# A change to a kernel

A Trainium2 kernel in raw Bass. Each change is traced through the code before it is run; then its result is given, and at the end why.

## The inputs

From the reference program:

~~~python
D_MODEL = 1024
BATCH = 1
SEQ = 512
DEPTH = 1
CHUNK = 64
MEM_LEN = 256
EPS = 1e-6
S5_WIDTH = D_MODEL // 2
S5_GROUP_DIM = 16
S5_GROUPS = S5_WIDTH // S5_GROUP_DIM
S5_STATE = 64
SGU_WIDTH = D_MODEL // 2
SGU_GROUPS = 4
SGU_GROUP_DIM = SGU_WIDTH // SGU_GROUPS
SGU_BLOCK = 2 * CHUNK
XA_HEADS = 4
XA_HEAD_DIM = 128
XA_WIDTH = XA_HEADS * XA_HEAD_DIM
N_BRANCHES = 3
D_FF = -(-8 * D_MODEL // (3 * 256)) * 256
SPLITS = (S5_WIDTH, S5_WIDTH + SGU_WIDTH, S5_WIDTH + 2 * SGU_WIDTH,
          S5_WIDTH + 2 * SGU_WIDTH + XA_WIDTH)
IN_WIDTH = S5_WIDTH + 2 * SGU_WIDTH + XA_WIDTH + N_BRANCHES * D_MODEL
kernel_name = "hybrid_s5_gmlp_memxattn_block"
~~~

The reference program's inputs, by name, type and shape:

~~~text
x: float32 [1, 512, 1024]
mem: float32 [1, 256, 1024]
g_mix: float32 [1, 1024]
w_in: float32 [1, 1024, 5120]
b_gate: float32 [1, 3072]
a_re: float32 [1, 32, 64]
a_im: float32 [1, 32, 64]
log_dt: float32 [1, 32]
bm_re: float32 [1, 32, 64, 16]
bm_im: float32 [1, 32, 64, 16]
cm_re: float32 [1, 32, 16, 64]
cm_im: float32 [1, 32, 16, 64]
d_skip: float32 [1, 512]
w_glu: float32 [1, 512, 512]
b_glu: float32 [1, 512]
g_sgu: float32 [1, 512]
beta_sgu: float32 [1, 512]
w_s: float32 [1, 4, 128, 128]
b_s: float32 [1, 4, 128]
g_mem: float32 [1, 1024]
w_kv: float32 [1, 1024, 1024]
w_a_out: float32 [1, 512, 1024]
w_b_out: float32 [1, 512, 1024]
w_c_out: float32 [1, 512, 1024]
w_out: float32 [1, 1024, 1024]
g_ffn: float32 [1, 1024]
w_gate: float32 [1, 1024, 2816]
w_up: float32 [1, 1024, 2816]
w_down: float32 [1, 2816, 1024]
g_final: float32 [1024]
~~~

## The kernel

This version passes the check below. Parts that the changes do not touch are left out, as marked.

~~~python
from contextlib import ExitStack
import concourse.bass as bass
import numpy as np
from concourse import mybir
P = 128
D = 1024
T = 512
M = 256
KD = D // P
WB = 512
KB = WB // P
FF = 2816
KF = FF // P
HEADS = 4
EPS = 1e-6
SCALE = 128.0 ** -0.5
TILE = 1024
# ... lines 18 to 30 left out
T_FF = T_WO + KD
T_DN = T_FF + 4 * (KF // 2)
TILES = T_DN + KF
WARM_UP = 10
RAW = 2
NS = 2
C_GMIX, C_GMEM, C_GFFN, C_GFIN = 0, 8, 16, 24
C_BGATE = 32
C_BGLU = C_BGATE + 24
C_ID = C_BGLU + 4
# ... lines 41 to 43 left out
C_BIM = C_BRE + 256
C_CRE = C_BIM + 256
C_CIM = C_CRE + 256
C_D = C_CIM + 256
N_SMALL = C_D + 16
TWO_PI = 2 * np.pi
ROUNDER = 12582912.0
PI_HI = 6.28125
PI_MID = float(np.float32(round((TWO_PI - PI_HI) * 2 ** 20) / 2 ** 20))
# ... lines 53 to 59 stand in the diff
    ALU = mybir.AluOpType
    AX = mybir.AxisListType.X
    ds = bass.ds
    with ExitStack() as ctx:
        def sem(name):
            return ctx.enter_context(nc.semaphore(name))
        base = (nc.sbuf_base + 63) // 64 * 64
        def at(name, off, shape, dt=F):
            return nc.alloc_sbuf_tensor_at(name, shape, dt, offset=off)
# ... lines 69 to 71 left out
        o_x = o_lo + NS * 4096
        o_h = o_x + 16384
        o_a = o_h + 32768
# ... lines 75 to 79 left out
        o_g = o_f + 8192
        o_uc = o_g + 6144
        o_s = o_uc + 8192
        o_d = o_s + (N_SMALL * 4 + 63) // 64 * 64
        raw = at("raw", o_raw, [P, RAW, TILE])
        w_hi = at("w_hi", o_hi, [P, NS, TILE], R)
        w_lo = at("w_lo", o_lo, [P, NS, TILE], R)
        xT = at("xT", o_x, [P, KD, T])
        bpow = [at(f"bpow{i}", o_x + 4096 * i, [P, L, BLOCKS, 16]) for i in range(2)]
# ... lines 89 to 97 stand in the diff
        memf = at("memf", o_a, [P, KD, M])
        qT = at("qT", o_a, [P, HEADS, T])
        kT = at("kT", o_a + 8192, [P, HEADS, M])
        vM = at("vM", o_a + 12288, [P, 2, WB])
        mgf = at("mgf", o_a, [P, KD, T])
        vtok = at("vtok", o_b, [P, 4, WB])
        mtok = at("mtok", o_b, [P, 2, D])
        ug = at("ug", o_b + 8192, [P, KB, T])
# ... lines 106 to 112 left out
        ca = [[at(f"ca{j}_{i}", o + 2560 * i, [P, ROUND, L + 1, CH]) for i in range(2)]
              for j, o in enumerate((o_b + 8192, o_u))]
# ... lines 115 to 133 left out
        act_hi = at("act_hi", o_a, [P, KF, T], R)
        act_lo = at("act_lo", o_a + KF * T * 4, [P, KF, T], R)
        assert o_a + 2 * KF * T * 4 == o_e
        xtok = at("xtok", o_e, [P, 4, D])
# ... lines 138 to 142 left out
        std = at("std", o_e + 10240, [P, T])
# ... lines 144 to 155 left out
        small = at("small", o_s, [P, N_SMALL])
        s5p = at("s5p", o_d, [P, 20, BLOCKS])
        o_d2 = o_d + 1280
        ones = at("ones", o_d2, [P, P])
        rstd = at("rstd", o_d2 + 512, [P, T])
        o_d3 = o_d2 + 2560
        (eps, hbias, tstd, trstd, mtstd, mtrstd, tssq) = (
            at(n, o_d3 + 128 * i, shape) for i, (n, shape) in enumerate((
                ("eps", [P, 1]), ("hbias", [P, 28]), ("tstd", [P, 4]), ("trstd", [P, 4]),
                ("mtstd", [P, 2]), ("mtrstd", [P, 2]), ("tssq", [P, 6]))))
        assert o_d3 + 128 * 7 <= nc.sbuf_usable_end, o_d3 + 128 * 7 - nc.sbuf_usable_end
        (stats, mv, vrs, vstd, smx, snm, ssum, srec) = (
            at(n, o_s + (4 * C_BRE + 63) // 64 * 64 + 128 * i, shape) for i, (n, shape) in enumerate((
                ("stats", [P, 4, 6]), ("mv", [P, 4, 2]), ("vrs", [P, 4]), ("vstd", [P, 4]),
                ("smx", [P, 16]), ("snm", [P, 16]), ("ssum", [P, 16]), ("srec", [P, 16]))))
        bank = [ctx.enter_context(nc.psum_tensor(f"bank{i}", [P, T], F)) for i in range(8)]
        ident = small[:, C_ID:C_ID + P]
        def fv(t):
            return t.bitcast(F)
        def flat(ap):
            return ap.rearrange("p a b -> p (a b)")
        def sems(names):
            return [sem(n) for n in names.split()]
        raw_loaded = [sem(f"raw_loaded{i}") for i in range(RAW)]
        first_loaded = [sem(f"first_loaded{i}") for i in range(4)]
        w_rounded, w_ready, w_half, first_rounded = sems("w_rounded w_ready w_half first_rounded")
        w_used = sem("w_used")
        x_loaded = [sem(f"x_loaded{i}") for i in range(4)]
        vec_loaded, small_loaded, mem_loaded, sgu_loaded, last_loaded = sems(
# ... lines 185 to 187 left out
        consts, wst_masked, warm_set, hbias_ready = sems("consts wst_masked warm_set hbias_ready")
        dve_step = sem("dve_step")
        norms = {n: dict(zip(("sq", "sum", "ssq", "std", "hi", "lo"),
                             sems(" ".join(f"{n}_{k}" for k in ("sq", "sum", "ssq", "std", "hi", "lo")))))
                 for n in ("x", "m", "f")}
        tok_sq, tok_std, diag_x, diag_m, wide_x, wide_m, rstd_ready, mrstd_ready = sems(
            "tok_sq tok_std diag_x diag_m wide_x wide_m rstd_ready mrstd_ready")
        za_taken, zv_taken, zq_taken, k_taken, v_taken, zu_scaled, zu_ready = sems(
            "za_taken zv_taken zq_taken k_taken v_taken zu_scaled zu_ready")
        var_ready, vstd_ready, vln_ready = sems("var_ready vstd_ready vln_ready")
        sgu_done, sgu_taken, yb_f, yb_hi_s, yb_lo_s = sems("sgu_done sgu_taken yb_f yb_hi_s yb_lo_s")
        sc_done, mx_ready, exp_done, p_ready = sems("sc_done mx_ready exp_done p_ready")
        pt_done, pt_act, pt_dve, pv_done, o_hi_s, o_lo_s = sems("pt_done pt_act pt_dve pv_done o_hi_s o_lo_s")
        dt_ready, ang_ready, trig_ready = sems("dt_ready ang_ready trig_ready")
        j1_g, j1_th, j1_merge = sems("j1_g j1_th j1_merge")
        uc_ready, pow_ready, pads_ready, ba_ready, ca_ready = sems("uc_ready pow_ready pads_ready ba_ready ca_ready")
        gt_done, gt_ready, toep_ready, vin_done, st_ready, y_done, y_taken = sems(
            "gt_done gt_ready toep_ready vin_done st_ready y_done y_taken")
        ya_hi_s, ya_lo_s, glu_th, y2_f, y2_hi_s, y2_lo_s = sems("ya_hi_s ya_lo_s glu_th y2_f y2_hi_s y2_lo_s")
# ... lines 207 to 220 stand in the diff
        SCORE_BANK, PT_BANK = (0, 2, 0, 0), (2, 2, 0, 2)
# ... lines 222 to 228 stand in the diff
                self.eng, self.s, self.base, self.n = eng, s, 0, 0
            def go(self, ins):
                ins.then_inc(self.s, 1)
                self.n += 1
            def wait(self):
                self.eng.wait_ge(self.s, self.base + self.n)
            def link(self, ins):
                self.go(ins)
                self.wait()
# ... lines 238 to 245 left out
        def _(sp):
            def load_weights(s, t, tile):
                sp.dma_start(raw[:, s, :], tile).then_inc(raw_loaded[s], 16)
            def load_x(i):
                sp.dma_start(xT[:, 2 * i:2 * i + 2, :], xt_d[:, 2 * i:2 * i + 2, :]).then_inc(x_loaded[i], 16)
            def load_first(t, j):
                c = slice(j * TILE // 2, (j + 1) * TILE // 2)
                sp.dma_start(raw[:, t, c], w_d[t, :, c]).then_inc(first_loaded[2 * t + j], 16)
            def next_weights(t):
                sp.wait_ge(w_ready, t + 1 - RAW)
                load_weights(t % RAW, t, w_d[t, :, :])
            sp.dma_start(small[:, 0:C_BRE], small_d[:, 0:C_BRE]).then_inc(vec_loaded, 16)
# ... lines 258 to 266 left out
            for t in range(4):
                sp.dma_start(xtok[:, t, :], xtok_d[:, t, :]).then_inc(xtok_loaded[t], 16)
            next_weights(3)
            sp.dma_start(small[:, C_BRE:N_SMALL], small_d[:, C_BRE:N_SMALL]).then_inc(small_loaded, 16)
            next_weights(4)
            sp.dma_start(memf[:, :, :], mem_d).then_inc(mem_loaded, 16)
            sp.dma_start(mtok[:, :, :], mtok_d).then_inc(mtok_loaded, 16)
            next_weights(5)
            sp.dma_start(sgu[:, :, :], sgu_d).then_inc(sgu_loaded, 16)
            for t in range(6, T_WO):
                next_weights(t)
                if t == T_J2 - 2:
                    sp.wait_ge(ba_ready, ROUNDS)
                    sp.wait_ge(ca_ready, ROUNDS)
                    for i in range(4):
                        load_x(i)
            with nc.sync.Fori(T_WO // RAW, TILES // RAW - 1) as i:
                for s in range(RAW):
                    sp.wait_ge(w_ready, i * RAW + (s + 1 - RAW))
                    load_weights(s, i * RAW + s, w_d[ds(i * RAW + s, 1), :, :].rearrange("a p n -> p (a n)"))
# ... lines 287 to 301 stand in the diff
            nc.gpsimd.memset(eps[:, :], EPS).then_inc(consts, 1)
            def low_weights(s, t, rounded=None):
                pool.wait_ge(w_rounded, t - 1 if rounded is None else rounded)
                nc.gpsimd.tensor_tensor(w_lo[:, s, :], raw[:, s, :], fv(w_hi[:, s, :]),
                                        ALU.subtract).then_inc(w_ready, 1)
            def low_half(s, j):
                c = slice(j * TILE // 2, (j + 1) * TILE // 2)
                return nc.gpsimd.tensor_tensor(w_lo[:, s, c], raw[:, s, c], fv(w_hi[:, s, c]), ALU.subtract)
            def low_weights_in_halves(s, t):
                pool.wait_ge(w_rounded, t - 1)
                for j, done in enumerate((w_half, w_ready)):
                    low_half(s, j).then_inc(done, 1)
            for t in range(NS):
                for j, done in enumerate((w_half, w_ready)):
# ... lines 316 to 321 left out
            nc.gpsimd.affine_select(out=wst, in_=wst, pattern=[[0, 4], [1, P]], compare_op=ALU.is_ge,
                                    fill=0.0, base=0, channel_multiplier=-1).then_inc(wst_masked, 1)
            for t in range(T_QK + 4, T_J1):
                low_weights_in_halves(t % NS, t)
            with nc.gpsimd.Fori(T_J1 // NS, TILES // NS - 1) as i:
                for s in range(NS):
                    low_weights(s, i * NS + s)
            pool.wait_ge(w_rounded, TILES - 3)
# ... lines 330 to 352 stand in the diff
                slot = t % NS
                act.wait_ge(raw_loaded[slot], 16 * (per // 2) * m + 16 * (t // 2))
                act.wait_ge(w_used, per * m + (t + 1 - NS))
                nc.scalar.activation(w_hi[:, slot, :], raw[:, slot, :], ACT.Copy).then_inc(w_rounded, 1)
            def round_first(t, j):
                c = slice(j * TILE // 2, (j + 1) * TILE // 2)
                act.wait_ge(first_loaded[2 * t + j], 16)
                nc.scalar.activation(w_hi[:, t, c], raw[:, t, c], ACT.Copy).then_inc(first_rounded, 1)
            def root(out, src):
                return nc.scalar.activation(out, src, ACT.Sqrt, bias=eps[:, 0:1], scale=1.0 / D)
            def round_tile(s, dst, src, gain, k):
                nc.scalar.activation(dst[:, k, :], src[:, k, :], ACT.Copy,
                                     scale=small[:, gain + k:gain + k + 1]).then_inc(s["hi"], 1)
            def round_x(i):
                act.wait_ge(x_loaded[i], 16)
                for k in (2 * i, 2 * i + 1):
                    round_tile(norms["x"], h_hi, xT, C_GMIX, k)
            def token_square(x, t, col):
                nc.scalar.activation(x[:, t, :], x[:, t, :], ACT.Square, accum_out=tssq[:, col:col + 1]
                                     ).then_inc(tok_sq, 1)
            act.wait_ge(consts, 1)
            nc.scalar.activation(tstd[:, 0:1], ones[:, 0:1], ACT.Exp)
            act.wait_ge(vec_loaded, 16)
            nc.scalar.activation(s5p[:, 0, :], small[:, C_LDT:C_LDT + 16], ACT.Exp).then_inc(dt_ready, 1)
# ... lines 377 to 395 left out
            root(tstd[:, :], tssq[:, 0:4]).then_inc(tok_std, 1)
            round_weights(T_ZV)
            act.wait_ge(mem_loaded, 16)
            for k in range(KD):
                round_tile(norms["m"], m_hi, memf, C_GMEM, k)
# ... lines 401 to 405 left out
            root(mtstd[:, :], tssq[:, 4:6]).then_inc(tok_std, 1)
            def chunked(q):
                for j in range(L):
                    src = uT[32 * q:32 * q + 32, :, :].rearrange("p m (c j) -> p m c j", j=L)
                    dst = uc[32 * j:32 * j + 32, :, :].rearrange("p (m q) c -> p m q c", q=ROUND)
                    nc.scalar.activation(dst[:, :, q, :], src[:, :, :, j], ACT.Copy).then_inc(uc_ready, 1)
# ... lines 412 to 419 left out
            act.wait_ge(w_used, T_ZV + 4)
            for c in range(4):
                nc.scalar.activation(vtok[:, c, :], bank[4 + c][:, :], ACT.Gelu_apprx_tanh,
                                     scale=trstd[:, c:c + 1]).then_inc(zv_taken, 1)
# ... lines 424 to 426 left out
            nc.scalar.activation(vstd[:, :], mv[:, :, 1], ACT.Sqrt, bias=eps[:, 0:1]).then_inc(vstd_ready, 1)
# ... lines 428 to 431 left out
            def softmax_exp(h):
                for tt in range(4):
# ... lines 434 to 438 left out
                    nc.scalar.activation(prob[:, i % 8, :], bank[b][:, (tt % 2) * M:(tt % 2 + 1) * M], ACT.Exp,
                                         bias=snm[:, i:i + 1], scale=SCALE, accum_out=ssum[:, i:i + 1]
# ... lines 441 to 444 left out
            def take_pt(h):
# ... lines 446 to 448 left out
                nc.scalar.activation(pT[:, h % 2, 0, :], bank[PT_BANK[h]][:, :], ACT.Copy).then_inc(pt_act, 1)
            def round_o(h):
                act.wait_ge(pv_done, h + 1)
                nc.scalar.activation(o_hiT[:, h, :], bank[4 + h % 2][:, :], ACT.Copy).then_inc(o_hi_s, 1)
            def round_yb(g):
                act.wait_ge(yb_f, g + 1)
                nc.scalar.activation(yb_hi[:, g, :], ug[:, g, :], ACT.Copy).then_inc(yb_hi_s, 1)
# ... lines 456 to 481 left out
            nc.scalar.mul(hbias[:, :], small[:, C_BGATE:C_BGATE + 28], 0.5).then_inc(hbias_ready, 1)
# ... lines 483 to 498 left out
            def spread_c(m):
                if m >= 2:
                    act.wait_ge(y_done, m - 1)
                for i, c0 in enumerate((C_CRE, C_CIM)):
                    for g in range(2):
                        pr, ch = slice(64 * g, 64 * g + 64), slice(16 * g, 16 * g + 16)
                        first = small[pr, c0:c0 + 256].rearrange("p (b h) -> p b h", h=16)[:, 4 * m:4 * m + 4, :]
# ... lines 506 to 543 left out
            def round_merged(g):
                act.wait_ge(j2_m, g + 1)
                nc.scalar.activation(mg_hi[:, g, :], mf[:, g % 2, :], ACT.Copy).then_inc(j2_hi, 1)
            def glu(t):
                act.wait_ge(w_used, T_GLU + t + 1)
# ... lines 549 to 552 left out
                for c in (2 * t, 2 * t + 1):
                    act.wait_ge(y2_f, c + 1)
                    nc.scalar.activation(y2_hi[:, c, :], y2f[:, c % 2, :], ACT.Copy).then_inc(y2_hi_s, 1)
# ... lines 556 to 562 left out
            for c in range(KB):
                nc.scalar.activation(ya_hi[:, c, :], yaf[:, c, :], ACT.Copy).then_inc(ya_hi_s, 1)
# ... lines 565 to 589 left out
            s = norms["f"]
            for k in range(KD):
                round_weights(T_WO + k + 2)
                act.wait_ge(x1_ready, k + 5)
                round_tile(s, h_hi, xT, C_GFFN, k)
                act.wait_ge(s["sum"], max(k, 1))
                nc.scalar.activation(sq[:, k % 2, :], xT[:, k, :], ACT.Square).then_inc(s["sq"], 1)
            round_weights(T_FF + 2)
            act.wait_ge(s["ssq"], 1)
            root(std[:, :], bank[4][:, :]).then_inc(s["std"], 1)
            with nc.scalar.Fori(0, KF // 2) as i:
                def round_hidden(n):
                    act.wait_ge(ff_act, 2 * i + (n + 1))
                    nc.scalar.activation(act_hi[:, ds(2 * i + n, 1), :], actf[:, n:n + 1, :], ACT.Copy
# ... lines 604 to 610 left out
                round_weights(T_FF + 5, i, 4)
                round_hidden(1)
                round_weights(T_FF + 6, i, 4)
            with nc.scalar.Fori(0, KF // 2 - 3) as i:
                for j in range(2):
                    round_weights(T_DN + 3 + j, i, 2)
            round_weights(T_DN + KF - 3)
            act.wait_ge(last_loaded, 16)
# ... lines 619 to 650 stand in the diff
            steps = Steps(dve, dve_step)
            go, link = steps.go, steps.link
            def tt(out, a, b, op):
                return V.tensor_tensor(out, a, b, op)
            def low_tile(s, hi, lo, src, gain, k):
                dve.wait_ge(s["hi"], k + 1)
                V.scalar_tensor_tensor(lo[:, k, :], src[:, k, :], small[:, gain + k:gain + k + 1], fv(hi[:, k, :]),
                                       ALU.mult, ALU.subtract).then_inc(s["lo"], 1)
# ... lines 659 to 661 left out
            are, aim = small[:, C_ARE:C_ARE + 16], small[:, C_AIM:C_AIM + 16]
# ... lines 663 to 667 left out
            link(tt(TH, aim, DT, ALU.mult))
            link(V.tensor_scalar(T0, TH, 1.0 / TWO_PI, ROUNDER, ALU.mult, ALU.add))
            link(V.tensor_scalar(T1, T0, ROUNDER, None, ALU.subtract))
            link(V.scalar_tensor_tensor(T0, T1, -PI_HI, TH, ALU.mult, ALU.add))
            link(V.scalar_tensor_tensor(T2, T1, -PI_MID, T0, ALU.mult, ALU.add))
            link(V.scalar_tensor_tensor(T0, T1, -PI_LO, T2, ALU.mult, ALU.add))
            link(V.tensor_scalar(RR, T0, SIN_MAX, -SIN_MAX, ALU.min, ALU.max))
            link(V.tensor_scalar(T1, RR, -1.0, None, ALU.mult))
            link(tt(T2, T1, RR, ALU.max))
            V.tensor_scalar(RC, T2, -1.0, HALF_PI, ALU.mult, ALU.add).then_inc(ang_ready, 1)
            for k in range(KD):
                if k % 2 == 0:
                    dve.wait_ge(x_loaded[k // 2], 16)
                low_tile(norms["x"], h_hi, h_lo, xT, C_GMIX, k)
# ... lines 682 to 687 left out
            go(V.tensor_scalar(T2, ARE, -1.0, None, ALU.add))
            link(tt(T3, T0, T1, ALU.add))
            link(V.reciprocal(T4, T3))
# ... lines 691 to 693 left out
            link(tt(T3, T0, T1, ALU.add))
            link(tt(FRE, T3, T4, ALU.mult))
# ... lines 696 to 698 left out
            link(tt(T3, T0, T1, ALU.subtract))
# ... lines 700 to 729 left out
            dve.wait_ge(w_used, 1)
# ... lines 731 to 740 left out
            V.tensor_copy(rstd[:, :], bank[7][:, :]).then_inc(rstd_ready, 1)
            dve.wait_ge(rstd_ready, 1)
            for c in range(KB):
                dve.wait_ge(w_used, T_ZA + c + 1)
                tt(uT[:, c, :], bank[c][:, :], rstd[:, :], ALU.mult).then_inc(za_taken, 1)
# ... lines 746 to 781 left out
            def take_qk(c):
                dve.wait_ge(w_used, T_QK + 2 * c + 1)
                tt(qT[:, c, :], bank[c][:, :], rstd[:, :], ALU.mult).then_inc(zq_taken, 1)
                dve.wait_ge(w_used, T_QK + 2 * c + 2)
                tt(kT[:, c, :], bank[4 + c][:, 0:M], mrstd[:, :], ALU.mult).then_inc(k_taken, 1)
            def normalize_v(c):
                link(V.scalar_tensor_tensor(vtok[:, c, :], vtok[:, c, :], mv[:, c, 0:1], sgu[:, 0, :],
                                            ALU.subtract, ALU.mult))
                V.scalar_tensor_tensor(vtok[:, c, :], vtok[:, c, :], vrs[:, c:c + 1], sgu[:, 1, :],
                                       ALU.mult, ALU.add).then_inc(vln_ready, 1)
# ... lines 792 to 829 left out
            def scale_u(c):
                dve.wait_ge(w_used, T_VU + 2 * c + 2)
                tt(ug[:, c, :], bank[6 + c % 2][:, :], rstd[:, :], ALU.mult).then_inc(zu_scaled, 1)
            def add_mix_bias(g):
# ... lines 834 to 837 left out
                bias = sgu[:, 2, g * P:(g + 1) * P].unsqueeze(1).to_broadcast([P, 4, P])
                tt(th[:, g % 2, :].rearrange("p (b t) -> p b t", b=4),
                   bank[b][:, :].rearrange("p (b t) -> p b t", b=4), bias, ALU.add).then_inc(sgu_taken, 1)
# ... lines 841 to 860 left out
            dve.wait_ge(w_used, T_VU + 7)
# ... lines 862 to 889 left out
            for m in range(ROUNDS):
                t0 = T_J1 + 6 * m
                blocks = slice(4 * m, 4 * m + 4)
                def scale_gate(n, idx):
                    dve.wait_ge(w_used, t0 + (0, 1, 3, 4)[idx] + 1)
                    dve.wait_ge(j1_merge, 4 * m + (0, 0, 1, 2)[idx])
                    tt(th[:, n, :], bank[n][:, :], rstd[:, :], ALU.mult).then_inc(j1_g, 1)
                def merge(first, n):
                    val = 4 * m + (0 if first else 2) + n + 1
                    dve.wait_ge(w_used, t0 + (3 if first else 6))
# ... lines 900 to 912 left out
                for i in range(2):
                    V.tensor_copy(flat(gt[i][:, :, :]), bank[4 + i][:, :]).then_inc(gt_ready, 1)
# ... lines 915 to 952 left out
                tt(st[1][:, :, 1:NC], q0, q2, ALU.add).then_inc(st_ready, 1)
# ... lines 954 to 956 left out
            def scale_gate0(g):
                dve.wait_ge(w_used, J2_TILE[g] + 1)
                if g >= 4:
                    dve.wait_ge(j2_prod, g - 3)
                tt(zg[:, g % 4, :], bank[G_BANK[g % 4]][:, :], rstd[:, :], ALU.mult).then_inc(j2_g, 1)
            def merge0(g):
                dve.wait_ge(w_used, J2_OUT[g // 2] + 1)
# ... lines 964 to 966 left out
                V.scalar_tensor_tensor(prod[:, :], zg[:, g % 4, :], 1.0, bank[Y_BANK[g % 4]][:, :],
                                       ALU.add, ALU.mult).then_inc(j2_prod, 1)
# ... lines 969 to 1004 left out
            s = norms["f"]
# ... lines 1006 to 1009 left out
            with nc.vector.Fori(0, 2) as i:
                for c in range(4):
                    dve.wait_ge(w_used, 4 * i + (T_WO + c + 1))
                    xi = xT[:, ds(4 * i + c, 1), :].rearrange("p a t -> p (a t)")
                    V.scalar_tensor_tensor(xi, bank[c][:, :], 0.5, xi, ALU.mult, ALU.add).then_inc(x1_ready, 1)
                    dve.wait_ge(x1_ready, 4 * i + (c + 5))
                    dve.wait_ge(s["hi"], 4 * i + (c + 1))
                    V.scalar_tensor_tensor(h_lo[:, ds(4 * i + c, 1), :].rearrange("p a t -> p (a t)"), xi,
                                           small[:, ds(4 * i + (C_GFFN + c), 1)],
                                           fv(h_hi[:, ds(4 * i + c, 1), :]).rearrange("p a t -> p (a t)"),
                                           ALU.mult, ALU.subtract).then_inc(s["lo"], 1)
                    dve.wait_ge(s["sq"], 4 * i + (c + 1))
                    dve.wait_ge(s["sum"], 4 * i + (c + 1))
                    tt(sqsum[:, :], sqsum[:, :], sq[:, c % 2, :], ALU.add).then_inc(s["sum"], 1)
                    dve.wait_ge(s["lo"], 4 * i + (c + 1))
            before(dve, ff_g, ff_u, ff_lo)
            dve.wait_ge(s["std"], 1)
            V.reciprocal(rstd[:, :], std[:, :]).then_inc(rstd_ready, 1)
            dve.wait_ge(rstd_ready, 2)
            with nc.vector.Fori(0, KF // 2) as i:
                for n in range(2):
                    dve.wait_ge(w_used, 4 * i + (T_FF + n + 1))
                    dve.wait_ge(ff_lo, 2 * i + 1)
                    tt(silu[:, n, :], bank[n][:, :], rstd[:, :], ALU.mult).then_inc(ff_g, 1)
                for n in range(2):
                    dve.wait_ge(w_used, 4 * i + (T_FF + n + 3))
                    tt(actf[:, n, :], bank[2 + n][:, :], rstd[:, :], ALU.mult).then_inc(ff_u, 1)
                    dve.wait_ge(ff_u, 2 * i + (n + 2))
                    dve.wait_ge(ff_silu, 2 * i + (n + 1))
                    tt(actf[:, n, :], actf[:, n, :], silu[:, n, :], ALU.mult).then_inc(ff_act, 1)
                for n in range(2):
# ... lines 1041 to 1086 stand in the diff
            def product(out, a, b, first, last):
                mm(out, a[0], b[0], start=first, stop=False)
                mm(out, a[0], b[1], start=False, stop=False)
                return mm(out, a[1], b[0], start=False, stop=last)
            def weight(slot, k, c0, n, width):
                lo = k * width + c0
                return w_hi[:, slot % NS, lo:lo + n], w_lo[:, slot % NS, lo:lo + n]
            def pair(hi, lo, k):
                return hi[:, k, :], lo[:, k, :]
            def column_tile(out, slot, x, kn, c0=0, width=P):
                for k in range(kn):
                    ins = product(out, weight(slot, k, c0, P, width), x(k), k == 0, k == kn - 1)
                return ins
            def tile_ready(t):
                pe.wait_ge(w_ready, t + 1)
            def h(k):
                return pair(h_hi, h_lo, k)
            def column_tile_in_halves(t, out, x):
                pe.wait_ge(w_half, t + 1)
                for k in range(KD):
                    if k == KD // 2:
                        tile_ready(t)
                    ins = product(out, weight(t, k, 0, P, P), x(k), k == 0, k == KD - 1)
                return ins
            def square_sum(s, b, width, count):
                pe.wait_ge(s["sum"], count)
                mm(bank[b][:, 0:width], ones[:, :], sqsum[:, 0:width], start=True, stop=True).then_inc(s["ssq"], 1)
            def wide_rows(b, diag, n, done):
                mm(bank[b][:, 0:n], ones[:, :], flat(diag), start=True, stop=True).then_inc(done, 1)
            def h_when_ready(k):
                pe.wait_ge(norms["x"]["lo"], k + 1)
                return h(k)
            pe.wait_ge(consts, 1)
            for i in range(WARM_UP):
                mm(bank[7][:, 0:P], ones[:, :], ones[:, :], start=True, stop=True)
            pe.wait_ge(warm_set, 1)
            for i in range(4):
                mm(bank[7][:, :], warm_r[:, 0:P], warm_r[:, :], start=True, stop=True)
            for i in range(4):
                mm(bank[7][:, :], warm_h[:, 0:P], warm_h[:, :], start=True, stop=True)
            for i in range(4):
                mm(bank[i][:, :], warm_r[:, 0:P], warm_r[:, :], start=True, stop=True)
            for j, ready in enumerate((w_half, w_ready)):
                for t in range(NS):
                    pe.wait_ge(ready, t + 1)
                    for k in range(4 * j, 4 * j + 4):
                        ins = product(bank[t][:, :], weight(t, k, 0, P, P), h_when_ready(k) if t == 0 else h(k),
                                      k == 0, k == KD - 1)
                    if j:
                        ins.then_inc(w_used, 1)
            for c in range(2, KB):
                column_tile_in_halves(T_ZA + c, bank[c][:, :], h).then_inc(w_used, 1)
            pe.wait_ge(diag_x, 1)
            wide_rows(7, xdiag[:, :, :], T, wide_x)
            for t in range(4):
# ... lines 1142 to 1155 left out
                ins.then_inc(w_used, 1)
            pe.wait_ge(norms["m"]["lo"], KD)
            pe.wait_ge(mrstd_ready, 1)
            for c in range(KB):
                pe.wait_ge(za_taken, c + 1)
                column_tile_in_halves(T_QK + 2 * c, bank[c][:, :], h).then_inc(w_used, 1)
                pe.wait_ge(zv_taken, c + 1)
                column_tile_in_halves(T_QK + 2 * c + 1, bank[4 + c][:, 0:M], lambda k: pair(m_hi, m_lo, k)
                                      ).then_inc(w_used, 1)
# ... lines 1165 to 1187 left out
            def value_weights(t):
# ... lines 1189 to 1197 left out
                ins.then_inc(w_used, 1)
            def zu(c):
                if c >= 2:
                    pe.wait_ge(zu_scaled, c - 1)
                column_tile_in_halves(T_VU + 2 * c + 1, bank[6 + c % 2][:, :], h).then_inc(w_used, 1)
# ... lines 1203 to 1282 left out
            for m in range(ROUNDS):
                t0 = T_J1 + 6 * m
                def gate(j, b, free):
# ... lines 1286 to 1288 left out
                    column_tile(bank[b][:, :], j, h, KD).then_inc(w_used, 1)
                def outs(j, hi, lo, ready, free):
# ... lines 1291 to 1296 left out
                    ins.then_inc(w_used, 1)
# ... lines 1298 to 1307 left out
            def gate0(g):
# ... lines 1309 to 1311 left out
                column_tile(bank[G_BANK[g % 4]][:, :], J2_TILE[g] % NS, h, KD).then_inc(w_used, 1)
            def out_a(q):
# ... lines 1314 to 1316 left out
                for n in range(2):
                    if q >= 2:
                        pe.wait_ge(j2_prod, 2 * (q - 2) + n + 1)
                    ins = column_tile(bank[Y_BANK[(2 * q + n) % 4]][:, :], t % NS, lambda k: pair(y2_hi, y2_lo, k), KB,
                                      n * P, 2 * P)
                ins.then_inc(w_used, 1)
# ... lines 1323 to 1330 left out
            for t in range(2):
                tile_ready(T_GLU + t)
                pe.wait_ge(ya_lo_s, KB)
                for n in range(2):
                    ins = column_tile(bank[Y_BANK[2 * t + n]][:, :], t, lambda k: pair(ya_hi, ya_lo, k), KB,
                                      n * P, 2 * P)
                ins.then_inc(w_used, 1)
# ... lines 1338 to 1345 left out
            with nc.tensor.Fori(0, 2) as i:
                def merged(k):
                    pe.wait_ge(j2_lo, k + 1)
                    return pair(mg_hi, mg_lo, k)
                for c in range(4):
                    pe.wait_ge(x1_ready, 4 * i + (c + 1))
                    pe.wait_ge(w_ready, 4 * i + (T_WO + c + 1))
                    column_tile(bank[c][:, :], c, merged if c == 0 else lambda k: pair(mg_hi, mg_lo, k), KD
                                ).then_inc(w_used, 1)
            def feed(i, g, free):
                for n in range(2):
                    pe.wait_ge(free, 2 * i + 1)
                    pe.wait_ge(w_ready, 4 * i + (T_FF + 2 * g + n + 1))
                    column_tile(bank[2 * g + n][:, :], n, h, KD).then_inc(w_used, 1)
            for n in range(2):
                tile_ready(T_FF + n)
                for k in range(KD):
                    pe.wait_ge(norms["f"]["lo"], k + 1)
                    ins = product(bank[n][:, :], weight(n, k, 0, P, P), h(k), k == 0, k == KD - 1)
# ... lines 1365 to 1439 stand in the diff
        part = w[:, c * P:(c + n) * P].reshape(-1, P, n * P)
        tiles.append(part.transpose(1, 0, 2).reshape(P, TILE))
    def rows(w, k, n=1):
        tiles.append(w[k * P:(k + n) * P].reshape(n, P, -1).transpose(1, 0, 2).reshape(P, TILE))
    za, zu, zv, zq, gates = np.split(w_in, [WB, 2 * WB, 3 * WB, 4 * WB], axis=1)
    for c in range(KB):
        columns(za, c)
    for k in range(0, KD, 2):
        rows(zv, k, 2)
# ... lines 1449 to 1451 left out
    for c in range(KB):
        rows(w_kv[:, WB:], 2 * c, 2)
# ... lines 1454 to 1470 left out
    for f in range(0, KF, 2):
# ... lines 1472 to 1474 left out
    for k in range(KF):
        rows(w_down, k)
    assert len(tiles) == TILES
    return np.stack(tiles)
def kernel(**inputs):
    import concourse.bacc as bacc
    from concourse.bass_utils import run_bass_kernel_spmd
    a = {k: np.asarray(v) for k, v in inputs.items()}
    def feature_major(x, n):
        return np.ascontiguousarray(x.reshape(n, KD, P).transpose(2, 1, 0))
    def token_major(x, n):
        return np.ascontiguousarray(x.reshape(n // P, P, D).transpose(1, 0, 2))
    def states(v):
        return v.reshape(BLOCKS, P).T
    def vector(v):
        return v.reshape(-1, P).T
    def b_rows(v):
        return v.reshape(BLOCKS, P, 16).transpose(1, 0, 2).reshape(P, 256)
    def c_rows(v):
        return b_rows(v.transpose(0, 2, 1))
    skip = np.tile(a["d_skip"][0].reshape(BLOCKS, CH).T, (L, 1))
    small = np.concatenate([
        vector(a["g_mix"][0]), vector(a["g_mem"][0]), vector(a["g_ffn"][0]), vector(a["g_final"]),
        vector(a["b_gate"][0]), vector(a["b_glu"][0]), np.eye(P, dtype=np.float32),
        states(a["a_re"][0]), states(a["a_im"][0]), states(np.broadcast_to(a["log_dt"][0][:, None], (32, 64))),
        b_rows(a["bm_re"][0]), b_rows(a["bm_im"][0]), c_rows(a["cm_re"][0]), c_rows(a["cm_im"][0]),
        skip], axis=1)
    wide = [np.broadcast_to(v.reshape(1, WB), (P, WB)) for v in (a["g_sgu"][0], a["beta_sgu"][0], a["b_s"][0])]
    mix = a["w_s"][0].transpose(2, 0, 1).reshape(P, WB)
    arrays = {
        "xt_dram": feature_major(a["x"], T),
        "xtok_dram": token_major(a["x"], T),
        "mem_dram": feature_major(a["mem"], M),
# ... lines 1508 to 1520 stand in the diff
~~~

## The check

Each version is built for the chip and then run in the instruction-level simulator with its race detector on. The run must end, and the outputs must be finite and agree with the reference within bounds. A version can fail by a data race, a semaphore race, a deadlock, NaN or inf, wrong values, a read of memory that it has not written, or a refusal by the build. The simulator fills memory that was never written with NaN and refuses most reads of bytes that still belong to an earlier tile.

## Change 1, to the kernel above

~~~diff
--- before.py
+++ after.py
@@ -53,7 +53,7 @@
 PI_LO = float(np.float32(TWO_PI - PI_HI - PI_MID))
 HALF_PI = float(np.float32(np.pi / 2))
 SIN_MAX = 3.1415925
-def build(nc, xt_d, xtok_d, mem_d, mtok_d, small_d, sgu_d, w_d, out_d):
+def build(nc, xt_d, xtok_d, mem_d, mtok_d, small_d, sgu_d, row_d, w_d, out_d):
     F = mybir.dt.float32
     R = mybir.dt.float32r
     ACT = mybir.ActivationFunctionType
@@ -89,9 +89,12 @@
         cpow = [at(f"cpow{i}", o_x + 8192 + 4096 * i, [P, L, BLOCKS, 16]) for i in range(2)]
         h_hi = at("h_hi", o_h, [P, KD, T], R)
         h_lo = at("h_lo", o_h + 16384, [P, KD, T], R)
-        osq = at("osq", o_h, [P, KD, T])
-        osum = at("osum", o_h + 16384, [P, 2, T])
-        spread = at("spread", o_h + 20480, [P, 4, P])
+        g_row = at("g_row", o_h + 4096, [P, D])
+        squares = at("squares", o_h + 8192, [P, 2, T])
+        x2g = at("x2g", o_h + 12288, [P, T])
+        (ssq0, ssq1, obias, ostd, orec) = (
+            at(n, o_h + 14336 + 128 * i, [P, 4]) for i, n in enumerate(("ssq0", "ssq1", "obias", "ostd", "orec")))
+        y_out = at("y_out", o_x, [P, 4, D])
         last_raw = at("last_raw", o_h, [P, TILE])
         last_hi = at("last_hi", o_h + 22528, [P, TILE], R)
         last_lo = at("last_lo", o_h + 26624, [P, TILE], R)
@@ -207,14 +210,9 @@
         j2_g, j2_th, j2_prod, j2_m, j2_hi, j2_lo = sems("j2_g j2_th j2_prod j2_m j2_hi j2_lo")
         x1_ready = sem("x1_ready")
         ff_g, ff_u, ff_silu, ff_act, ff_hi, ff_lo = sems("ff_g ff_u ff_silu ff_act ff_hi ff_lo")
-        dn_part, part_taken = sems("dn_part part_taken")
-        dn_done, x2_ready, x2_sq, sum_dve, sum_pool, xg_ready = sems(
-            "dn_done x2_ready x2_sq sum_dve sum_pool xg_ready")
-        o_ssq, o_std, diag_ready, o_wide, o_rstd = sems("o_ssq o_std diag_ready o_wide o_rstd")
-        out_dve, out_pool, out_stored = sems("out_dve out_pool out_stored")
-        OUT_DVE, OUT_POOL = range(0, 6), range(6, KD)
-        HALF = T // 2
-        HALVES = (slice(0, HALF), slice(HALF, T))
+        x1_turned, dn_done, o_sq, o_bias, o_std, o_rec, x2g_ready = sems(
+            "x1_turned dn_done o_sq o_bias o_std o_rec x2g_ready")
+        row_loaded, out_dve, out_act, out_stored = sems("row_loaded out_dve out_act out_stored")
         def before(eng, *sems):
             for x in sems:
                 eng.drain().then_inc(x, 1)
@@ -222,7 +220,6 @@
         SGU_BANK = (6, 7, 0, 1)
         J2_TILE = [T_J2 + t for t in (0, 1, 2, 3, 6, 7, 10, 11)]
         J2_OUT = [T_J2 + t for t in (8, 9, 12, 13)]
-        WIDE_BANKS = ((1, 2), (3, 4))
         Y_BANK, G_BANK = (2, 3, 6, 7), (0, 1, 4, 5)
         class Steps:
             def __init__(self, eng, s):
@@ -287,15 +284,16 @@
             next_weights(TILES - 2)
             sp.wait_ge(w_used, T_DN)
             sp.dma_start(last_raw[:, :], w_d[TILES - 1, :, :]).then_inc(last_loaded, 16)
-            for h, tokens in enumerate(HALVES):
-                for k in (0, 2, 6, 4):
-                    if k in OUT_DVE:
-                        sp.wait_ge(out_dve, len(OUT_DVE) * h + k + 2)
+            sp.dma_start(g_row[:, :], row_d).then_inc(row_loaded, 16)
+            for t in range(4):
+                for n in range(2):
+                    if t == 3 and n == 1:
+                        sp.wait_ge(out_act, 1)
                     else:
-                        sp.wait_ge(out_pool, len(OUT_POOL) * h + k - OUT_POOL[0] + 2)
-                    sp.dma_start(out_d[k:k + 2, :, tokens].rearrange("k p t -> p k t"), xT[:, k:k + 2, tokens]
-                                 ).then_inc(out_stored, 16)
-            sp.wait_ge(out_stored, 16 * KD)
+                        sp.wait_ge(out_dve, 2 * t + n + 1)
+                    cols = slice(n * T, (n + 1) * T)
+                    sp.dma_start(out_d[t, :, cols], y_out[:, t, cols]).then_inc(out_stored, 16)
+            sp.wait_ge(out_stored, 16 * 8)
         @block.gpsimd
         def _(pool):
             nc.gpsimd.memset(ones[:, :], 1.0)
@@ -330,23 +328,6 @@
             nc.gpsimd.tensor_tensor(last_lo[:, :], last_raw[:, :], fv(last_hi[:, :]), ALU.subtract
                                     ).then_inc(w_ready, 1)
             low_weights(0, TILES - 2, TILES - 2)
-            def sum_odd(h, tokens):
-                pool.wait_ge(x2_sq, KD * h + 4)
-                nc.gpsimd.tensor_tensor(osum[:, 1, tokens], osq[:, 1, tokens], osq[:, 3, tokens], ALU.add
-                                        ).then_inc(sum_pool, 1)
-                pool.wait_ge(x2_sq, KD * h + 6)
-                pool.wait_ge(sum_pool, 2 * h + 1)
-                nc.gpsimd.tensor_tensor(osum[:, 1, tokens], osum[:, 1, tokens], osq[:, 5, tokens], ALU.add
-                                        ).then_inc(sum_pool, 1)
-            def scale_out(h, tokens):
-                pool.wait_ge(o_rstd, h + 1)
-                for k in OUT_POOL:
-                    pool.wait_ge(xg_ready, len(OUT_POOL) * h + k - OUT_POOL[0] + 1)
-                    nc.gpsimd.tensor_tensor(xT[:, k, tokens], xT[:, k, tokens], rstd[:, tokens], ALU.mult
-                                            ).then_inc(out_pool, 1)
-            for step in (sum_odd, scale_out):
-                for h, tokens in enumerate(HALVES):
-                    step(h, tokens)
         @block.scalar
         def _(act):
             def round_weights(t, m=0, per=0):
@@ -619,32 +600,20 @@
             nc.scalar.activation(last_hi[:, :], last_raw[:, :], ACT.Copy).then_inc(w_rounded, 1)
             round_weights(T_DN + KF - 2)
             nc.scalar.activation(tstd[:, :], trstd[:, :], ACT.Sqrt)
-            def square_x2(h, k):
-                act.wait_ge(x2_ready, KD * h + k + 1)
-                nc.scalar.activation(osq[:, k, HALVES[h]], xT[:, k, HALVES[h]], ACT.Square).then_inc(x2_sq, 1)
-            def times_gain(h):
-                for k in OUT_POOL:
-                    act.wait_ge(x2_sq, KD * h + k + 1)
-                    nc.scalar.activation(xT[:, k, HALVES[h]], xT[:, k, HALVES[h]], ACT.Copy,
-                                         scale=small[:, C_GFIN + k:C_GFIN + k + 1]).then_inc(xg_ready, 1)
-            def last_root(h):
-                act.wait_ge(o_ssq, h + 1)
-                root(tstd[:, 2 * h:2 * h + 2], bank[0][:, 0:2]).then_inc(o_std, 1)
-            def take_wide(h):
-                act.wait_ge(o_wide, 2 * h + 2)
-                nc.scalar.activation(rstd[:, HALVES[h]], bank[WIDE_BANKS[h][1]][:, 0:HALF], ACT.Copy
-                                     ).then_inc(o_rstd, 1)
-            for k in range(KD):
-                square_x2(0, k)
-            times_gain(0)
-            for k in range(KD):
-                square_x2(1, k)
-                if k == 3:
-                    last_root(0)
-            times_gain(1)
-            take_wide(0)
-            last_root(1)
-            take_wide(1)
+            for t in range(4):
+                for n, ssq in enumerate((ssq0, ssq1)):
+                    act.wait_ge(dn_done, 2 * t + n + 1)
+                    if t:
+                        act.wait_ge(o_sq, 2 * t + n - 1)
+                    nc.scalar.activation(squares[:, n, :], bank[2 * t + n][:, :], ACT.Square,
+                                         accum_out=ssq[:, t:t + 1]).then_inc(o_sq, 1)
+                act.wait_ge(o_sq, 2 * t + 2)
+                act.wait_ge(o_bias, t + 1)
+                nc.scalar.activation(ostd[:, t:t + 1], ssq1[:, t:t + 1], ACT.Sqrt, bias=obias[:, t:t + 1],
+                                     scale=1.0 / D).then_inc(o_std, 1)
+            act.wait_ge(x2g_ready, 1)
+            act.wait_ge(o_rec, 4)
+            nc.scalar.activation(y_out[:, 3, T:D], x2g[:, :], ACT.Copy, scale=orec[:, 3:4]).then_inc(out_act, 1)
         @block.vector
         def _(dve):
             V = nc.vector
@@ -1041,46 +1010,20 @@
                     dve.wait_ge(ff_hi, 2 * i + (n + 1))
                     tt(act_lo[:, ds(2 * i + n, 1), :], actf[:, n:n + 1, :], fv(act_hi[:, ds(2 * i + n, 1), :]),
                        ALU.subtract).then_inc(ff_lo, 1)
-            def add_x1(h, k):
-                tokens = HALVES[h]
-                dve.wait_ge(dn_done, KD * h + k + 1)
-                tt(xT[:, k, tokens], bank[k][:, tokens], xT[:, k, tokens], ALU.add).then_inc(x2_ready, 1)
-                if k in (3, 5, 7):
-                    dve.wait_ge(x2_sq, KD * h + k)
-                    if k > 3:
-                        dve.wait_ge(sum_dve, 3 * h + k // 2 - 1)
-                    tt(osum[:, 0, tokens], osq[:, 0, tokens] if k == 3 else osum[:, 0, tokens],
-                       osq[:, k - 1, tokens], ALU.add).then_inc(sum_dve, 1)
-            def spread_root(h):
-                dve.wait_ge(o_std, h + 1)
-                c = slice(2 * h, 2 * h + 2)
-                link(V.reciprocal(trstd[:, c], tstd[:, c]))
-                tt(spread[:, c, :], ident.unsqueeze(1).to_broadcast([P, 2, P]),
-                   trstd[:, c].unsqueeze(2).to_broadcast([P, 2, P]), ALU.mult).then_inc(diag_ready, 1)
-            def scale_out(h, tiles):
-                dve.wait_ge(o_wide, 2 * h + 1)
-                for k in tiles:
-                    V.scalar_tensor_tensor(xT[:, k, HALVES[h]], xT[:, k, HALVES[h]],
-                                           small[:, C_GFIN + k:C_GFIN + k + 1], bank[WIDE_BANKS[h][0]][:, 0:HALF],
+            dve.wait_ge(row_loaded, 16)
+            for t in range(4):
+                dve.wait_ge(o_sq, 2 * t + 1)
+                V.tensor_scalar(obias[:, t:t + 1], ssq0[:, t:t + 1], 1.0 / D, EPS, ALU.mult, ALU.add).then_inc(o_bias, 1)
+                if t == 3:
+                    dve.wait_ge(dn_done, 8)
+                    tt(x2g[:, :], bank[7][:, :], g_row[:, T:D], ALU.mult).then_inc(x2g_ready, 1)
+                dve.wait_ge(o_std, t + 1)
+                V.reciprocal(orec[:, t:t + 1], ostd[:, t:t + 1]).then_inc(o_rec, 1)
+                dve.wait_ge(o_rec, t + 1)
+                for n in range(1 if t == 3 else 2):
+                    cols = slice(n * T, (n + 1) * T)
+                    V.scalar_tensor_tensor(y_out[:, t, cols], bank[2 * t + n][:, :], orec[:, t:t + 1], g_row[:, cols],
                                            ALU.mult, ALU.mult).then_inc(out_dve, 1)
-            for k in range(KD):
-                if k < KD - 1:
-                    dve.wait_ge(dn_part, k + 1)
-                else:
-                    dve.wait_ge(w_used, T_DN + KF - 2)
-                tt(xT[:, k, :], bank[k][:, :], xT[:, k, :], ALU.add).then_inc(part_taken, 1)
-            dve.wait_ge(part_taken, KD)
-            for k in range(KD):
-                add_x1(0, k)
-            for k in range(KD):
-                if k == 4:
-                    spread_root(0)
-                add_x1(1, k)
-            dve.wait_ge(x2_ready, 2 * KD)
-            scale_out(0, OUT_DVE[:4])
-            spread_root(1)
-            scale_out(0, OUT_DVE[4:])
-            scale_out(1, OUT_DVE)
         @block.tensor
         def _(pe):
             mm = nc.tensor.matmul
@@ -1365,75 +1308,51 @@
                 ins.then_inc(w_used, 1)
             square_sum(norms["f"], 4, T, KD + 1)
             feed(0, 1, ff_u)
+            def turn_x1(t):
+                for n in range(2):
+                    for j in range(4):
+                        ins = mm(bank[2 * t + n][:, j * P:(j + 1) * P], xT[:, 4 * n + j, t * P:(t + 1) * P], ident,
+                                 start=j == 0, stop=False)
+                ins.then_inc(x1_turned, 1)
+            pe.wait_ge(norms["f"]["std"], 1)
+            turn_x1(2)
+            turn_x1(3)
             with nc.tensor.Fori(1, KF // 2) as i:
                 feed(i, 0, ff_g)
                 feed(i, 1, ff_u)
-            def down(slot, n, x, first, last):
-                return product(bank[n][:, :], weight(slot, 0, n * P, P, 0), x, first, last)
+            def down(hi, lo, w, t, n, last=False):
+                o = bank[2 * t + n][:, :]
+                cols, rows = slice(n * T, (n + 1) * T), slice(t * P, (t + 1) * P)
+                mm(o, hi[:, rows], w[0][:, cols], start=False, stop=False)
+                mm(o, hi[:, rows], w[1][:, cols], start=False, stop=False)
+                return mm(o, lo[:, rows], w[0][:, cols], start=False, stop=last)
+            def slot_weights(s):
+                return w_hi[:, s, :], w_lo[:, s, :]
             for k in range(2):
                 tile_ready(T_DN + k)
-                for n in (4, 5, 6, 7, 0, 1, 2, 3):
-                    if k == 0 and n == 0:
+                for t in (2, 3, 0, 1):
+                    if k == 0 and t == 0:
                         pe.wait_ge(ff_g, KF + 1)
                         pe.wait_ge(ff_u, KF + 1)
+                        turn_x1(0)
+                        turn_x1(1)
                     pe.wait_ge(ff_lo, k + 2)
-                    ins = down(k, n, pair(act_hi, act_lo, k), k == 0, False)
+                    for n in range(2):
+                        ins = down(act_hi[:, k, :], act_lo[:, k, :], slot_weights(k), t, n)
                 ins.then_inc(w_used, 1)
             pe.wait_ge(ff_lo, KF - 1)
-            with nc.tensor.Fori(1, KF // 2 - 2) as i:
-                for j in range(2):
-                    pe.wait_ge(w_ready, 2 * i + (T_DN + j + 1))
-                    x = [a[:, ds(2 * i + j, 1), :].rearrange("p a t -> p (a t)") for a in (act_hi, act_lo)]
-                    for n in range(KD):
-                        ins = down(j, n, x, False, False)
-                    ins.then_inc(w_used, 1)
-            for k in (KF - 4, KF - 3):
+            for k in range(2, KF - 2):
                 tile_ready(T_DN + k)
-                for n in range(KD):
-                    ins = down(k, n, pair(act_hi, act_lo, k), False, k == KF - 3)
-                    if k == KF - 3 and n < KD - 1:
-                        ins.then_inc(dn_part, 1)
+                for t in range(4):
+                    for n in range(2):
+                        ins = down(act_hi[:, k, :], act_lo[:, k, :], slot_weights(k % 2), t, n)
                 ins.then_inc(w_used, 1)
-            def last_products(h, n):
-                cols = slice(n * P, (n + 1) * P)
-                weights = ((w_hi[:, 0, cols], w_lo[:, 0, cols]), (last_hi[:, cols], last_lo[:, cols]))
-                for k, w in zip((KF - 2, KF - 1), weights):
-                    x = act_hi[:, k, HALVES[h]], act_lo[:, k, HALVES[h]]
-                    ins = product(bank[n][:, HALVES[h]], w, x, k == KF - 2, k == KF - 1)
-                ins.then_inc(dn_done, 1)
-            def last_sum(h):
-                pe.wait_ge(sum_dve, 3 * h + 3)
-                pe.wait_ge(sum_pool, 2 * h + 2)
-                pe.wait_ge(x2_sq, KD * h + KD)
-                sums = (osum[:, 0, HALVES[h]], osum[:, 1, HALVES[h]], osq[:, KD - 1, HALVES[h]])
-                for t in range(HALF // P):
-                    for i, x in enumerate(sums):
-                        ins = mm(bank[0][:, t:t + 1], x[:, t * P:(t + 1) * P], ones[:, 0:1],
-                                 start=i == 0, stop=i == len(sums) - 1)
-                ins.then_inc(o_ssq, 1)
-            def widen(h):
-                pe.wait_ge(diag_ready, h + 1)
-                for b in WIDE_BANKS[h]:
-                    mm(bank[b][:, 0:HALF], ones[:, :], flat(spread[:, 2 * h:2 * h + 2, :]), start=True, stop=True
-                       ).then_inc(o_wide, 1)
             pe.wait_ge(ff_lo, KF + 1)
             tile_ready(TILES - 1)
-            for n in range(KD):
-                pe.wait_ge(part_taken, n + 1)
-                last_products(0, n)
-            for n in range(KD):
-                pe.wait_ge(x2_ready, n + 1)
-                last_products(1, n)
-                if n == 3:
-                    pe.wait_ge(x2_ready, KD + 1)
-                    last_sum(0)
-                if n == 6:
-                    pe.wait_ge(x2_ready, KD + 3)
-                    widen(0)
-            pe.wait_ge(o_std, 1)
-            last_sum(1)
-            pe.wait_ge(x2_ready, KD + 5)
-            widen(1)
+            for t in range(4):
+                for n in range(2):
+                    down(act_hi[:, KF - 2, :], act_lo[:, KF - 2, :], slot_weights(0), t, n)
+                    down(act_hi[:, KF - 1, :], act_lo[:, KF - 1, :], (last_hi, last_lo), t, n, True).then_inc(dn_done, 1)
 def _stream(w_in, w_kv, w_glu, w_a, w_b, w_c, w_out, w_gate, w_up, w_down):
     tiles = []
     def columns(w, c, n=1):
@@ -1508,13 +1427,14 @@
         "mtok_dram": token_major(a["mem"], M),
         "small_dram": np.ascontiguousarray(small),
         "sgu_dram": np.ascontiguousarray(np.stack([*wide, mix], axis=1)),
+        "row_dram": np.ascontiguousarray(np.broadcast_to(a["g_final"].reshape(1, D), (P, D))),
         "w_dram": _stream(*(a[k][0] for k in ("w_in", "w_kv", "w_glu", "w_a_out", "w_b_out", "w_c_out", "w_out",
                                               "w_gate", "w_up", "w_down"))),
     }
     nc = bacc.Bacc("TRN2", target_bir_lowering=False, num_devices=1)
     args = [nc.dram_tensor(n, x.shape, mybir.dt.from_np(x.dtype), kind="ExternalInput").ap()
             for n, x in arrays.items()]
-    out = nc.dram_tensor("out_dram", (KD, P, T), mybir.dt.float32, kind="ExternalOutput").ap()
+    out = nc.dram_tensor("out_dram", (T // P, P, D), mybir.dt.float32, kind="ExternalOutput").ap()
     build(nc, *args, out)
     r = run_bass_kernel_spmd(nc, [arrays], core_ids=[0])
-    return r.results[0]["out_dram"].reshape(D, T).T.reshape(1, T, D)
+    return r.results[0]["out_dram"].reshape(1, T, D)
~~~

### Trace

1. The hunks, in order:
 - Signature: `row_d` goes between `sgu_d` and `w_d`.
 - Buffers: `osq`, `osum` and `spread` go. `g_row`, `squares`, `x2g` and five [P,4] columns enter at `o_h`, and `y_out` enters at `o_x`.
 - Semaphores: the old tail set goes. `x1_turned dn_done o_sq o_bias o_std o_rec x2g_ready row_loaded out_dve out_act out_stored` replace it. `WIDE_BANKS` goes.
 - SP: a `g_row` load and eight stores.
 - Pool: the tail sums and scaling go.
 - ACT: squares with accumulation from banks 0 to 7, a root, and one output half.
 - DVE: bias, `x2g`, reciprocal and seven output halves.
 - PE: `turn_x1` into banks 0 to 7, then a token-major `down`.
 - Host: `row_dram`, and the output shape becomes (4,128,1024).

2. Host order. The dict gives xt, xtok, mem, mtok, small, sgu, row, w. The signature has the same order. `row_dram` is [128,1024], the shape of `g_row`. The output row 128t+p is `out_d[t,p,:]`, so the plain reshape to (1,512,1024) is right.

3. Bytes at `o_h`. `last_raw` takes 0 to 4096, `g_row` 4096 to 8192, `squares` 8192 to 12288 and `x2g` 12288 to 14336. The columns take 14336 to 14976. `last_hi` takes 22528 to 26624 and `last_lo` 26624 to 30720. None overlap. `y_out` is 4*1024*4 = 16384 bytes, exactly `xT`. No region grows.

4. Does the `g_row` load overwrite a live `h_hi`? SP has passed `sp.wait_ge(w_used, T_DN)`, which the last feed tile meets, and PE reads `h_hi` no later. The DVE reads of `h_hi` precede PE's `lo` waits. DVE waits `row_loaded` 16 before it uses the row. Closed.

5. Is `turn_x1` algebraically right? `lhsT = xT[:, 4n+j, t*P:(t+1)*P]` and `rhs = ident`, both fp32, give [token, feature] at columns j*128 of bank 2t+n. Features 512n+128j follow. For j = 0 `start` clears the whole bank's bits. For j = 1 to 3 the bits are clear, so each overwrites its own columns and sets them. The PSUM page of the Trainium skill gives this rule. Afterwards all 512 columns are set, and `down` with `start=False` adds. x1 is thereby included once.

6. Are banks 4 to 7 free at `turn_x1(2)`? Bank 4 held the square sum that `root(std[:, :], bank[4][:, :])` reads, and PE waits `norms["f"]["std"]` 1. Banks 5, 6 and 7 were read by the merge products, whose results feed `mg_hi` and `mg_lo` through `j2_lo`, on which PE waited. Feeds write `bank[2 * g + n]`, banks 0 to 3 only, so the turned values survive the loop. `xT` is complete, since `lo` 8 follows DVE's wait on `x1_ready`. Some merge lines are left out, but the printed waits chain.

7. Can the new wait on `std` deadlock? ACT reaches the root after `round_weights(T_FF + 2)`, which needs `w_used` T_FF+1, given by the first tile of feed 0. It then needs `ssq` 1, issued before `feed(0, 1, ff_u)`. Neither needs a later PE instruction. Closed.

8. Banks 0 to 3 at `turn_x1(0)`. `ff_g` is 1 from `before` plus 22, which gives 23 = KF+1, and `ff_u` likewise. Both are waited, so the DVE reads of these banks are over.

9. The `down` products. `rows(w_down, k)` gives [ff, 1024]. `act_hi[:, k, rows]` is [ff,128 tokens], and the moving side is 512 features, within one bank. Trips: k = 0 and 1 use slots 0 and 1. k = 2 to 19 use `k % 2`, one `w_used` each, as many as the two removed loops gave (16 + 2). k = 20 uses slot 0 and k = 21 uses `last_hi`/`last_lo`, both behind `tile_ready(TILES - 1)`. `ff_lo` reaches 23 = KF+1. `dn_done` ends at 8.

10. ACT's loop. At t = 0, `dn_done` 1 releases the bank 0 square into `ssq0` (`o_sq` 1), and `dn_done` 2 releases bank 1 (`o_sq` 2). `o_bias` 1 comes from DVE after `o_sq` 1. The root is sqrt(ssq1/D + ssq0/D + EPS), which is correct. At t = 1 the reuse of `squares[:, 0, :]` waits `o_sq` 1, its previous writer. At t = 3 the waits are 5 and 6, also met. No cycle appears.

11. DVE against ACT, t = 0, 1, 2. DVE reads banks 2t and 2t+1 after `o_std` t+1, which follows `o_sq` 2t+2, so ACT is done with both. ACT has moved to banks 2t+2 and 2t+3, and PE finished banks 2t and 2t+1 earlier. These never share a bank.

12. DVE against ACT, t = 3. DVE executes `dve.wait_ge(o_sq, 2 * t + 1)`, value 7, which is the bank 6 square. It then does `dve.wait_ge(dn_done, 8)` and reads `bank[7][:, :]` into `x2g`. ACT for t = 3, n = 1 does `act.wait_ge(dn_done, 8)`, `act.wait_ge(o_sq, 6)`, and reads `bank[7][:, :]` for the Square. Does anything order the two? The bank 7 square brings `o_sq` to 8, and DVE does not wait for 8 before `x2g`. ACT waits `x2g_ready` only after its loop. Nothing orders them.

13. Do they overlap in time? Bank 7's last products are six 512-column matmuls behind `dn_done` 7, so both engines will normally be parked on `dn_done` 8 and released together. Each then reads 512 columns on all 128 partitions. The PSUM page of the Trainium skill says two engines on one bank and quadrant collide even when both only read, with an error raised and wrong data for the readers. The removed code had kept such readers apart: `WIDE_BANKS = ((1, 2), (3, 4))` computed the same sums twice, one copy for DVE and one for ACT. The new code has no second copy of bank 7. The suspicion stands.

14. Outputs. `y_out` overwrites `xT` only after `dn_done`, which follows every transpose on PE. ACT's half waits `x2g_ready` 1 and `o_rec` 4. `out_dve` reaches 7, and SP waits 1 to 7 and then `out_act` 1. `out_stored` reaches 8*16 = 128. The Pool removals leave no waiter, and `x1_turned` has none.

15. Weighing. Arithmetic, space, counts and has_written handling all close. The one open place is bank 7, where the ACT Square and the DVE multiply by `g_row` are released by the same `dn_done` 8 with no order between them. Both are reads, so values would survive a checker that looks only for writes; that is the main doubt. By the chip's rule it is a PSUM bank conflict, and the forecast is that this is met first.

Verdict before the run: it fails with a data race (chance of passing: 40 in 100).

### Result

The version failed with a data race.

~~~text
PsumBankConflict: PSUM bank conflict (core 0): Activation READ(bank7) and the earlier DVE READ(bank7) both use PSUM bank 7, partitions 0-31, and nothing orders them: the earlier instruction is DVE instruction #602 and engine Activation is only synchronized with DVE instructions through #597.
Prior Instruction I-2288 : DVE TensorTensor wait:S[dn_done]>=8 out=[dt.float32@x2g_61_set:[[512, 128], [1, 512]]] in=[dt.float32@bank7_set:[[512, 128], [1, 512]], dt.float32@g_row_59_set+512:[[1024, 128], [1, 512]]] op=AluOpType.mult  update:S[x2g_ready]++1
Current Instruction I-1193 : ACT Activation wait:S[o_sq]>=6 out=[dt.float32@squares_60_set+512:[[1024, 128], [1, 512]], dt.float32@ssq1_63_set+3:[[4, 128], [1, 1]]] in=[dt.float32@bank7_set:[[512, 128], [1, 512]], 0, 1, 0] func=ActivationFunctionType.Square  update:S[o_sq]++1
~~~

## Trying a fix

Steps 12 and 13 found this: DVE #602 is the `x2g` multiply, and I-1193 is ACT's Square into `ssq1` column 3. ACT knows DVE only through #597, likely the bias counted by `o_bias` 3. A repair must order these two reads of `bank7`; DVE can wait for the Square.

~~~diff
--- before.py
+++ after.py
@@ -1016,5 +1016,5 @@
                 V.tensor_scalar(obias[:, t:t + 1], ssq0[:, t:t + 1], 1.0 / D, EPS, ALU.mult, ALU.add).then_inc(o_bias, 1)
                 if t == 3:
-                    dve.wait_ge(dn_done, 8)
+                    dve.wait_ge(o_sq, 8)
                     tt(x2g[:, :], bank[7][:, :], g_row[:, T:D], ALU.mult).then_inc(x2g_ready, 1)
                 dve.wait_ge(o_std, t + 1)
~~~

The bank 7 Square is the eighth increment of `o_sq`, so DVE now reads that bank only after ACT and, through ACT's own `dn_done` wait, after PE. The Square needs `o_sq` 6 and `dn_done` 8, neither of which needs `x2g`, so no cycle arises. The root and the output half read no bank 7. The remaining risk is a later fault in the stores or values, which the traced counts make unlikely. Chance of passing: 88 in 100.

The patched version passed the check.

The run confirms that one wait orders the two reads of bank 7 and that no further fault shows under this check; the patched version was not run on a chip. The patch cures the fault. It gives up only the overlap of the `x2g` multiply with the bank 7 Square, which the bank rule forbids anyway; the multiply can still overlap ACT's root. The printed code shows no second place to mend.

## Why change 1 failed

The deciding rule is that of the Trainium skill's PSUM page, that two engines may not use one bank and quadrant at once, reads included. Before the change each squared value was read from `xT` in SBUF, and the two wide copies lay in separate banks, so no bank of the tail had two unordered readers. A chip would be exposed too: the page reports `PSUM_COLLISION` and mostly wrong data for overlapping ScalarE and VectorE reads. This kernel on a chip: not run.

The trace in hindsight. The forecast was right, and steps 12 and 13 decided it. The result settles step 15's doubt whether the checker looks at pairs of reads: it does. The patched version, changed in one wait, passed as a whole, which agrees with the closures on `turn_x1`, the has_written bits, the overlays and the counts without testing each alone. Step 6 names the wrong reader for bank 5: `G_BANK` makes it a gate bank, read by `scale_gate0` into `zg`, and of banks 5, 6 and 7 only banks 6 and 7 are read by the product in `merge0`. That product takes `zg` as an input, so the step's conclusion stands. Step 6 rested partly on left-out merge lines, and step 13's joint release on a likely timing, not a certain one.

To carry over. When two engines use the same PSUM bank and quadrant, even if both only read, find the wait that orders one use after the other; two waits on the same producer count order neither.
